# A change to a kernel

A Trainium2 kernel in raw Bass. Each change is traced through the code before it is run; then its result is given, and at the end why.

## The inputs

From the reference program:

~~~python
D_MODEL = 2048
BATCH = 1
SEQ = 512
DEPTH = 1
CHUNK = 64
N_MIXERS = 2
EPS = 1e-6
SSM_EXPAND = 2
D_INNER = SSM_EXPAND * D_MODEL
SSM_HEADDIM = 64
SSM_HEADS = D_INNER // SSM_HEADDIM
SSM_GROUPS = 8
SSM_HEADS_PER_GROUP = SSM_HEADS // SSM_GROUPS
SSM_STATE = 128
SSM_CONV = 4
SSD_CHUNK = CHUNK
CONV_DIM = D_INNER + 2 * SSM_GROUPS * SSM_STATE
SSM_IN = D_INNER + CONV_DIM + SSM_HEADS
DT_MIN = 1e-3
DT_MAX = 1e-1
POOL_EXPAND = 2
D_POOL = POOL_EXPAND * D_MODEL
POOL_WINDOWS = (2, 4, 8, 16)
POOL_GROUPS = len(POOL_WINDOWS)
POOL_GROUP_DIM = D_POOL // POOL_GROUPS
D_MIX = D_MODEL
D_RNN = D_MIX // 2
RNN_BLOCKS = 16
RNN_BLOCK = D_RNN // RNN_BLOCKS
CONV_WIDTH = 4
LRU_C = 8.0
MLA_HEADS = 8
QK_NOPE = 128
QK_ROPE = 64
V_HEAD = 128
D_ATT = MLA_HEADS * V_HEAD
Q_LORA = 512
KV_LORA = 512
ROPE_THETA = 10000.0
Q_BLOCK = 128
IN_SPLITS = (D_RNN, D_RNN, Q_LORA, KV_LORA, QK_ROPE, D_ATT)
D_IN = D_RNN + D_RNN + Q_LORA + KV_LORA + QK_ROPE + D_ATT
ADA_SCALE = 0.5
def setup_inputs(seed=0):
    out = dict(first_inputs(seed))
    for name, value in second_inputs(seed + 1).items():
        if name != "x":
            out[name + "_2"] = value
    return out
def setup_inputs(seed=0):
    import zlib
    import numpy as np
    out = dict(_drawn_inputs(seed))
    spreads = {}
    factors = {'ssm_conv_b': 5.634,
     'b_ada_2': 5.668,
     'conv_b_2': 8.0,
     'b_rg_a_2': 200.0,
     'b_rg_x_2': 64.0,
     'q_a_norm_2': 8.0,
     'w_uq_2': 3.723,
     'kv_a_norm_2': 8.0,
     'q_norm_nope_2': 8.0,
     'q_norm_rope_2': 8.0,
     'k_norm_nope_2': 8.0,
     'k_norm_rope_2': 8.0,
     'w_rg_a_2': 2.772}
    for name, (base, spread) in spreads.items():
        noise = np.random.default_rng([zlib.crc32(name.encode()), seed]).standard_normal(out[name].shape)
        drawn = base * np.exp(spread * noise) if base else spread * noise
        out[name] = __import__('jax').numpy.asarray(drawn.astype(out[name].dtype))
    for name, factor in factors.items():
        out[name] = (out[name] * factor).astype(out[name].dtype)
    return out
~~~

## The kernel

This version passes the check below. Parts that the changes do not touch are left out, as marked.

~~~python
from contextlib import ExitStack
import numpy as np
import concourse.bass as bass
from concourse import mybir
F32 = mybir.dt.float32
F32R = mybir.dt.float32r
I32 = mybir.dt.int32
ALU = mybir.AluOpType
ACT = mybir.ActivationFunctionType
AX_X = mybir.AxisListType.X
P = 128
SEQ = 512
NT = SEQ // P
# ... lines 14 to 35 left out
DT_UNITS = KB // UKT
# ... lines 37 to 39 left out
ROW_LN, ROW_QA, ROW_KVA = 96, 112, 116
ROW_NORM = 224
# ... lines 42 to 46 left out
ATT_HEADS = 8
NOPE, ROPE, VH = 128, 64, 128
QH = NOPE + ROPE
PAIRS = ATT_HEADS // 2
# ... lines 51 to 53 left out
SM_SCALE = float(QH) ** -0.5
SERIES_TO = 0.25
NEG = -1.0e30
TKT, TCOL = 2, 512
OUT1_UPP = D_INNER // P // TKT
OUT2_UPP = KB // TKT
OUT_PANELS = D // TCOL
# ... lines 61 to 65 left out
U_GA = U_QKV + QKV_PANELS * UPP
U_KR = U_GA + GA_PANELS * UPP
U_PAIR = U_KR + DT_UNITS
U_OUT2 = U_PAIR + PAIRS * 4
U_END = U_OUT2 + OUT_PANELS * OUT2_UPP
# ... lines 71 to 77 stand in the diff
class Steps:
    def __init__(self, eng, sem):
        self.eng, self.sem, self.n, self.base = eng, sem, 0, 0
    def done(self, instruction):
        instruction.then_inc(self.sem, 1)
        self.n += 1
    def wait(self, behind=0):
        self.eng.wait_ge(self.sem, self.base + (self.n - behind))
    def enter(self, g, per):
        self.base = (g - 1) * per
        self.first = self.n
    def leave(self, times, per):
        assert self.n - self.first == per, (self.n - self.first, per)
        self.n = self.first + times * per
        self.base = 0
def columns(ap, start, size):
    return ap[:, bass.ds(start, size)]
def build_program(nc, x, ln_g, final_g, ssm_w_in, ssm_conv_w, ssm_conv_b, ssm_dt_bias, ssm_a_log, ssm_d,
                  ssm_norm_g, ssm_w_out, c_2, positions_2, w_ada_2, b_ada_2, w_in_2, conv_w_2, conv_b_2,
                  w_rg_a_2, b_rg_a_2, w_rg_x_2, b_rg_x_2, lru_lambda_2, q_a_norm_2, w_uq_2, kv_a_norm_2,
                  w_ukv_2, q_norm_nope_2, q_norm_rope_2, k_norm_nope_2, k_norm_rope_2, w_out_2, inv_freq, out):
    ctx = ExitStack()
    with ctx:
        sem_names = {}
        def sem(name):
            assert name not in sem_names
            sem_names[name] = ctx.enter_context(nc.semaphore(name))
            return sem_names[name]
        def sb(name, shape, dt=F32, scope=ctx):
            return scope.enter_context(nc.sbuf_tensor(name, shape, dt))
# ... lines 108 to 112 left out
        ps = ctx.enter_context(nc.psum_tensor("ps", [P, 8, 512], F32))
# ... lines 114 to 116 left out
        ident = sb("ident", [P, P])
# ... lines 118 to 122 left out
        rsq, rskv, krs = small[:, 12:16], small[:, 16:20], small[:, 20:24]
# ... lines 124 to 172 left out
        rope_t = sb("rope_t", [P, 2, NT, ROPE // 2])
# ... lines 174 to 178 left out
        x1p = sb("x1p", [P, NT, TCOL], F32, scope_o)
# ... lines 180 to 192 left out
        scope_a = ExitStack()
        c_hi = sb("c_hi", [P, 2 * LORA_KB, SEQ], F32R, scope_a)
        c_lo = sb("c_lo", [P, 2 * LORA_KB, SEQ], F32R, scope_a)
        q_tok = sb("q_tok", [P, NT, 2, QH], F32, scope_a)
        kv_tok = sb("kv_tok", [P, NT, 2, NOPE + VH], F32, scope_a)
        sqt = sb("sqt", [P, NT, 2, QH], F32, scope_a)
        prob = sb("prob", [P, 2, SEQ], F32, scope_a)
        pt = sb("pt", [P, NT, SEQ], F32, scope_a)
        qt = sb("qt", [P, 2, SEQ], F32, scope_a)
        kt = sb("kt", [P, 2, SEQ], F32, scope_a)
        qpt = sb("qpt", [P, SEQ], F32, scope_a)
        kpt = sb("kpt", [P, SEQ], F32, scope_a)
        vt = sb("vt", [P, NT, 2, VH], F32, scope_a)
# ... lines 206 to 212 stand in the diff
        sm = sb("sm", [P, 4, 8], F32, scope_a)
        scope_a.close()
        scope_z = ExitStack()
        y2_hi = sb("y2_hi", [P, KB, SEQ], F32R, scope_z)
        y2_lo = sb("y2_lo", [P, KB, SEQ], F32R, scope_z)
        xo = sb("xo", [P, NT, TCOL], F32, scope_z)
        oo = sb("oo", [P, NT, TCOL], F32, scope_z)
# ... lines 220 to 231 left out
        invf = sb("invf", [P, ROPE // 2], F32, scope_e2)
# ... lines 233 to 251 left out
        unit_used = sem("unit_used")
# ... lines 253 to 334 left out
        gains_landed = sem("gains_landed")
# ... lines 336 to 345 left out
        kpe_turned = sem("kpe_turned")
        kpt_ready = sem("kpt_ready")
        q_read = sem("q_read")
        kv_read = sem("kv_read")
        sq_ready = sem("sq_ready")
# ... lines 351 to 358 stand in the diff
        max_ready = sem("max_ready")
        exp_ready = sem("exp_ready")
        prob_ready = sem("prob_ready")
        prob_turned = sem("prob_turned")
        pt_ready = sem("pt_ready")
        head_summed = sem("head_summed")
        head_read = sem("head_read")
        ga_tanh_ready = sem("ga_tanh_ready")
# ... lines 367 to 384 left out
        def walk(eng, body, steps=None, per=0):
            body(0, False, True)
            with eng.Fori(1, GROUPS) as g:
                if steps:
                    steps.enter(g, per)
                body(g, True, True)
            if steps:
                steps.leave(GROUPS - 1, per)
            body(GROUPS, True, False)
        @block.sync
        def _(sp):
            sp.wait_ge(rows_zeroed, 1)
            def rows(start, ap):
                t, r = divmod(start, P)
                n = ap.shape[0]
# ... lines 400 to 416 left out
            sp.dma_start(bias_b[:], ssm_dt_bias[0].partition_broadcast(P)).then_inc(small_landed, 16)
            sp.dma_start(alog_b[:], ssm_a_log[0].partition_broadcast(P)).then_inc(small_landed, 16)
# ... lines 419 to 423 left out
            sp.wait_ge(unit_used, DT_UNITS)
            sp.wait_ge(cs_stored, 16)
            def body(g, prev, cur):
                if not cur:
                    return
                for u in range(GU):
# ... lines 430 to 442 left out
                    wait = sp.snap(g * GU + u + DT_UNITS - RING + 1) if prev else u + DT_UNITS - RING + 1
                    loads = [(to, rows_, sp.snap(at) if prev else at, n) for to, rows_, at, n in loads]
                    sp.wait_ge(lo_ready, wait)
                    for to, rows_, at, n in loads:
                        sp.dma_start(to, rows_[:, :, bass.ds(at, n)]).then_inc(raw_landed[s], 16)
# ... lines 448 to 463 left out
            sp.sem_inc(x1_free, 16)
            with sp.Fori(0, OUT_PANELS) as i:
                at = sp.snap(i * TCOL)
                for u in range(OUT1_UPP):
# ... lines 468 to 470 left out
                    if u == OUT1_UPP // 2:
                        n = sp.snap(i * 16 + 16)
                        sp.wait_ge(x1_free, n)
                        sp.dma_start(x1p[:], x_tok[:, :, bass.ds(at, TCOL)]).then_inc(x_in_landed, 16)
# ... lines 475 to 482 left out
            sp.wait_ge(unit_used, U_RNN)
            sp.wait_ge(x1_free, 16 * (OUT_PANELS + 1))
            sp.dma_start(gateb[:], b_ada_2[0, 2 * D:].partition_broadcast(P)).then_inc(gateb_landed, 16)
# ... lines 486 to 488 left out
            sp.dma_start(fgb[:], final_g.partition_broadcast(P)).then_inc(fgb_landed, 16)
            sp.dma_start(rt_i[:], positions_2[0].rearrange("(t p) -> p t", p=P),
                         allow_slow_non_contiguous=True).then_inc(rope_in_landed, 16)
            sp.dma_start(invf[:], inv_freq.partition_broadcast(P)).then_inc(rope_in_landed, 16)
# ... lines 493 to 524 left out
            def out2_rest(i):
# ... lines 526 to 529 left out
                sp.dma_start(xo[:], x1n_tok[:, :, bass.ds(at, TCOL)]).then_inc(xo_landed, 16)
                out2_units(i, range(RING, OUT2_UPP))
            out2_units(0, range(RING))
            sp.wait_ge(unit_used, U_OUT2)
            sp.wait_ge(head_read, ATT_HEADS)
            sp.sem_inc(xo_free, 1)
# ... lines 536 to 540 left out
        def _(pool):
# ... lines 542 to 558 left out
            pool.sem_inc(consts_made, 1)
# ... lines 560 to 563 left out
            def load_cs(g, c):
                src = cs_rows[bass.ds(g * HPG, HPG), c * Q:(c + 1) * Q]
                pool.dma_start(csb[:, c % 2, :, :], src.partition_broadcast(P)).then_inc(csb_landed[c % 2], 16)
            load_cs(0, 0)
            load_cs(0, 1)
            pool.sem_inc(yt_free, 1)
            def body(g, prev, cur):
                gp = g - 1
                if prev:
# ... lines 573 to 575 left out
                    if cur:
# ... lines 577 to 579 left out
                if cur:
                    pool.wait_ge(ada_used, g * KB + KB)
                    pool.dma_start(columns(ada_part, g * ADA_COLS, ADA_COLS), ada_acc[:]).then_inc(ada_stored, 16)
                if prev:
# ... lines 584 to 595 left out
                    pool.sem_inc(yt_free, 1)
            walk(pool, body, st, 2 * GB)
            pool.wait_ge(unit_used, U_OUT1)
# ... lines 599 to 607 left out
            pool.sem_inc(gates_free, 1)
            with pool.Fori(0, RNN_BLOCKS) as j:
                pool.wait_ge(gates_free, j + 1)
                for kind, w in enumerate((w_rg_a_2, w_rg_x_2)):
                    for h in range(2):
                        pool.dma_start(wblk[h * 64:(h + 1) * 64, kind, h * 64:(h + 1) * 64],
                                       w[0, bass.ds(j * 2 + h, 1), :, :].rearrange("o i j -> (o i) j")
# ... lines 615 to 629 stand in the diff
            for t in range(NT):
                act.wait_ge(x_landed[t], 16)
                if t:
                    act.wait_ge(xss_ready, t)
# ... lines 634 to 638 left out
            nc.scalar.activation(th_c[:], cols[:, ROW_C:ROW_C + KB], ACT.Tanh, scale=0.5
                                 ).then_inc(c_tanh_ready, 1)
            def hi(g, u):
# ... lines 642 to 646 left out
                else:
                    act.wait_ge(raw_landed[s], (g * 7 + 1 + 2 + u // RING + u // (3 * UPP)) * 16)
                    act.wait_ge(unit_used, before - RING + 1)
                    n = UNIT
                nc.scalar.activation(w_hi[:, s, 0:n], w_raw[:, s, 0:n], ACT.Copy).then_inc(hi_ready, 1)
            for u in range(DT_UNITS):
                hi(None, u)
            for kb in range(KB):
                act.wait_ge(x_turned, kb + 1)
                nc.scalar.activation(hn_hi[:, kb, :], ps[:, kb % 8, :], ACT.Copy,
                                     scale=cols[:, ROW_LN + kb:ROW_LN + kb + 1]).then_inc(hn_hi_ready, 1)
            act.wait_ge(dt_abs_ready, 1)
            nc.scalar.activation(dtv[1][:], dtv[1][:], ACT.Exp, scale=-1.0)
# ... lines 660 to 664 left out
            def take_raw(g, j):
                act.wait_ge(unit_used, g * GU + (j + 1) * UPP + DT_UNITS)
# ... lines 667 to 669 left out
                nc.scalar.activation(xraw[:, 2 * j:2 * j + 2, 3:], ps[:, b:b + 2, :], ACT.Copy
# ... lines 671 to 679 left out
            def z_tanh(g, j):
                act.wait_ge(unit_used, g * GU + (4 + j) * UPP + DT_UNITS)
# ... lines 682 to 706 left out
            def split_hi(unit, slot, landed):
                act.wait_ge(raw_landed[slot], landed * 16)
                act.wait_ge(unit_used, unit - RING + 1)
                nc.scalar.activation(w_hi[:, slot, :], w_raw[:, slot, :], ACT.Copy).then_inc(hi_ready, 1)
            act.wait_ge(yt_free, GROUPS + 1)
            act.wait_ge(unit_used, U_OUT1)
# ... lines 713 to 716 left out
            for b in range(D_INNER // P):
# ... lines 718 to 720 left out
                nc.scalar.activation(y_hi[:, b, :], y_in[:, j % 2, b % 2, :], ACT.Copy,
                                     scale=cols[:, ROW_NORM + b:ROW_NORM + b + 1]).then_inc(y_hi_ready, 1)
            with act.Fori(0, OUT_PANELS) as i:
# ... lines 724 to 727 left out
                act.dma_start(x1_tok[:, :, bass.ds(i * TCOL, TCOL)], x1p[:]).then_inc(x1_free, 16)
# ... lines 729 to 747 left out
            nc.scalar.activation(le[1][:], le[1][:], ACT.Exp, scale=-1.0).then_inc(lru_exp_ready, 1)
            act.wait_ge(angles_ready, 1)
            for k in range(2):
                nc.scalar.activation(rope_t[:, k, :, :], ra[1 - k][:], ACT.Sin).then_inc(rope_ready, 1)
            act.wait_ge(x1n_stored, 16 * NT)
            act.wait_ge(xh_ready, NT)
            def panels(part, unit, count, dst, lru=None):
                fb = part * 8
                with act.Fori(0, count) as i:
                    for u in range(UPP):
                        if u == UPP - 1:
                            act.wait_ge(f_bank_done, i + (part * 4 + 1))
                            nc.scalar.activation(dst[:, bass.ds(i * 2, 1), :], ps[:, 0:1, :], ACT.Copy
                                                 ).then_inc(f_bank_freed, 1)
                            act.wait_ge(unit_used, i * UPP + (unit + UPP))
                            nc.scalar.activation(dst[:, bass.ds(i * 2 + 1, 1), :], ps[:, 1:2, :], ACT.Copy
# ... lines 764 to 768 left out
                        if u == 1:
                            act.wait_ge(gates_summed, i + (lru + 1))
                            nc.scalar.activation(lt[1][:], ps[:, 4, :], ACT.Tanh, bias=lc[:, 5:6], scale=0.5)
                            nc.scalar.activation(lt[2][:], ps[:, 5, :], ACT.Tanh, bias=lc[:, 6:7], scale=0.5
                                                 ).then_inc(gates_free, 1)
                            nc.scalar.activation(lt[3][:], gr[:, bass.ds(j, 1), :].rearrange("p o n -> p (o n)"),
                                                 ACT.Tanh, scale=0.5).then_inc(gates_ready, 1)
# ... lines 776 to 785 left out
            for u in range(RING):
                split_hi(U_PAIR + u, u, landed_before(U_PAIR) + 1)
            act.wait_ge(rnn_done, RNN_BLOCKS)
            act.wait_ge(unit_used, U_PAIR)
# ... lines 790 to 794 left out
            for b in range(2 * LORA_KB):
                at = ROW_QA + b
                nc.scalar.activation(c_hi[:, b, :], qkvc[:, b, :], ACT.Copy, scale=cols[:, at:at + 1]
                                     ).then_inc(c_hi_ready, 1)
            act.wait_ge(kr_ready, 1)
# ... lines 800 to 814 stand in the diff
                            act.wait_ge(prob_turned, gp * 8 + k - 1)
# ... lines 816 to 835 stand in the diff
            pair(PAIRS, True, False)
            act.wait_ge(head_read, ATT_HEADS)
            act.wait_ge(unit_used, U_OUT2)
            for b in range(KB):
                src = xr[:, b, :] if b < 8 else ga[:, b - 8, :]
                nc.scalar.activation(y2_hi[:, b, :], src, ACT.Copy).then_inc(y2_hi_ready, 1)
            def out2_panel(i, last):
# ... lines 843 to 847 left out
                act.dma_start(out_tok[:, :, bass.ds(i * TCOL, TCOL)], oo[:]).then_inc(out_stored, 16)
            with act.Fori(0, OUT_PANELS - 1) as i:
# ... lines 850 to 853 left out
        def _(dve):
# ... lines 855 to 858 left out
            st.done(nc.vector.reciprocal(xrs[:], xrs[:]))
# ... lines 860 to 876 left out
            for kb in range(KB):
                dve.wait_ge(hn_hi_ready, kb + 1)
                nc.vector.scalar_tensor_tensor(hn_lo[:, kb, :], ps[:, kb % 8, :],
                                               cols[:, ROW_LN + kb:ROW_LN + kb + 1],
                                               hn_hi[:, kb, :].bitcast(F32), ALU.mult, ALU.subtract
                                               ).then_inc(hn_lo_ready, 1)
            def lo(g, u):
# ... lines 884 to 886 left out
                nc.vector.tensor_tensor(w_lo[:, s, 0:n], w_raw[:, s, 0:n], w_hi[:, s, 0:n].bitcast(F32),
                                        ALU.subtract).then_inc(lo_ready, 1)
# ... lines 889 to 891 left out
            dve.wait_ge(unit_used, DT_UNITS)
# ... lines 893 to 934 left out
            def ada_rows(g, k):
# ... lines 936 to 943 left out
                ins = nc.vector.scalar_tensor_tensor(ada_acc[:], ada_raw[:, k % 2, :], silu_c[:, k:k + 1],
                                                     ada_acc[:], ALU.mult, ALU.add)
                ins.then_inc(ada_used, 1)
# ... lines 947 to 975 left out
            def chunk_prepare(gp, c):
# ... lines 977 to 982 left out
                for r in range(HPG):
                    ins = nc.vector.tensor_scalar(seg[:, r, :], csb[:, s, r, :], cs[:, r:r + 1], 0.0,
                                                  ALU.subtract, ALU.min)
                ins.then_inc(seg_ready, 1)
# ... lines 987 to 1019 left out
            def chunk_skip(gp, c):
# ... lines 1021 to 1023 left out
                for b in range(GB):
                    ins = nc.vector.scalar_tensor_tensor(
                        yt[:, b, c * Q:(c + 1) * Q], xst[:, b, c * Q:(c + 1) * Q], gd[:, b:b + 1],
                        ps[:, 7, b * P:(b + 1) * P], ALU.mult, ALU.add)
                ins.then_inc(yt_ready, 1)
# ... lines 1029 to 1061 left out
            def split_lo(unit, slot):
                dve.wait_ge(hi_ready, unit + 1)
                nc.vector.tensor_tensor(w_lo[:, slot, :], w_raw[:, slot, :], w_hi[:, slot, :].bitcast(F32),
                                        ALU.subtract).then_inc(lo_ready, 1)
# ... lines 1066 to 1070 left out
            nc.vector.reciprocal(yrs, yrs).then_inc(yrs_ready, 1)
            dve.wait_ge(yrs_ready, 1)
            dve.sem_inc(d_bank_freed, NT)
# ... lines 1074 to 1081 left out
            with dve.Fori(0, OUT_PANELS) as i:
                for u in range(OUT1_UPP):
                    if u == OUT1_UPP - 1:
                        dve.wait_ge(x_in_landed, i * 16 + 16)
                        for t in range(NT):
                            if t < NT - 1:
                                dve.wait_ge(d_bank_done, i * (NT - 1) + t + 1)
                            else:
                                dve.wait_ge(unit_used, i * OUT1_UPP + (U_OUT1 + OUT1_UPP))
# ... lines 1091 to 1110 left out
            for j in range(D // 512):
                at = slice(j * 512, (j + 1) * 512)
                ins = nc.vector.tensor_tensor(gateb[:, at], gateb[:, at], ps[:, j, :], ALU.add)
            ins.then_inc(ada_cols_ready, 1)
# ... lines 1115 to 1118 left out
            for kb in range(KB + 1):
# ... lines 1120 to 1124 left out
                if kb:
                    dve.wait_ge(h_hi_ready, kb)
                    at = slice((kb - 1) % 4 * SEQ, ((kb - 1) % 4 + 1) * SEQ)
                    nc.vector.tensor_tensor(h_lo[:, kb - 1, :], adab[:, at], h_hi[:, kb - 1, :].bitcast(F32),
                                            ALU.subtract).then_inc(h_lo_ready, 1)
            dve.sem_inc(f_bank_freed, 2)
# ... lines 1131 to 1200 left out
            def lru_conv(xb, j):
# ... lines 1202 to 1204 left out
                for k in (2, 1, 0):
                    off = TAPS - 1 - k
                    st.wait()
                    ins = nc.vector.scalar_tensor_tensor(lt[0][:, off:], xb[:, 0:SEQ - off], lc[:, k:k + 1],
# ... lines 1209 to 1211 left out
                ins.then_inc(xc_ready, 1)
            def lru_logs(gb, n):
# ... lines 1214 to 1232 left out
                nc.vector.tensor_tensor(lt[4][:], lt[4][:], lt[5][:], ALU.subtract).then_inc(var_ready, 1)
# ... lines 1234 to 1244 left out
            for u in range(RING):
                split_lo(U_PAIR + u, u)
            for b in range(2 * LORA_KB):
                dve.wait_ge(c_hi_ready, b + 1)
                at = ROW_QA + b
                nc.vector.scalar_tensor_tensor(c_lo[:, b, :], qkvc[:, b, :], cols[:, at:at + 1],
                                               c_hi[:, b, :].bitcast(F32), ALU.mult, ALU.subtract
                                               ).then_inc(c_lo_ready, 1)
            dve.wait_ge(unit_used, U_PAIR)
            nc.vector.tensor_copy(kr_tok[:], ps[:, 0:NT, 0:ROPE]).then_inc(kr_ready, 1)
            dve.wait_ge(kr_squared, 1)
            st.done(nc.vector.tensor_reduce(krs, sqt[:, :, 0, 0:ROPE], AX_X, ALU.add))
            st.wait()
            st.done(mean_eps(krs, krs, ROPE))
# ... lines 1259 to 1261 left out
            dve.sem_inc(latent_var_ready, 1)
            dve.wait_ge(latent_std_ready, 1)
            st.done(nc.vector.reciprocal(small[:, 12:24], small[:, 12:24]))
            st.wait()
            def rotate(dst, src, shape):
                cos, sin = (rope_t[:, k, :, :] for k in range(2))
                temps = [a[:] for a in rt]
                if len(shape) == 3:
                    temps = [a[:, :, 0, :] for a in rt]
                else:
                    cos, sin = (a.unsqueeze(2).broadcast_to(shape) for a in (cos, sin))
                lo_, hi_ = src[..., 0:ROPE // 2], src[..., ROPE // 2:ROPE]
                for a, (h_, c_) in zip(temps, ((lo_, cos), (hi_, sin), (lo_, sin), (hi_, cos))):
                    st.done(nc.vector.tensor_tensor(a, h_, c_, ALU.mult))
                st.wait()
                for d in dst:
                    st.done(nc.vector.tensor_tensor(d[..., 0:ROPE // 2], temps[0], temps[1], ALU.subtract))
                    last = nc.vector.tensor_tensor(d[..., ROPE // 2:ROPE], temps[2], temps[3], ALU.add)
                    if d is not dst[-1]:
                        st.done(last)
                return last
            dve.wait_ge(gains_landed, 64)
            st.done(nc.vector.tensor_tensor(kr_tok[:], kr_tok[:], krs.unsqueeze(2).broadcast_to([P, NT, ROPE]),
# ... lines 1285 to 1291 stand in the diff
            nc.vector.tensor_copy(kpt[:], ps[:, 5, :]).then_inc(kpt_ready, 1)
# ... lines 1293 to 1304 stand in the diff
                        dve.wait_ge(ga_tanh_ready, g)
                        st.done(nc.vector.scalar_tensor_tensor(gth[:], gth[:], 1.0, ga[:, bass.ds(gp * 2, 2), :],
                                                               ALU.add, ALU.mult))
                    if prev and k < 8:
# ... lines 1309 to 1314 left out
                    if prev and 1 <= k < 9:
                        j = k - 1
                        n = (j % 4 + 1) * P
                        dve.wait_ge(exp_ready, gp * 8 + j + 1)
                        st.done(nc.vector.reciprocal(sm[:, 3, j:j + 1], sm[:, 2, j:j + 1]))
# ... lines 1320 to 1322 left out
                    if prev and k == 8:
                        head_out(gp, 0)
                    if prev and k >= 3:
# ... lines 1326 to 1331 left out
                                              ps[:, 6, 0:(qb + 1) * P].rearrange("p (k q) -> p k q", q=P)
                                              ).then_inc(pt_ready, 1)
                    if cur and k == 4:
                        dve.wait_ge(sq_ready, g * 2 + 1)
                        st.done(nc.vector.tensor_reduce(nrm[:, 0, :, :], sqt[:, :, :, 0:NOPE], AX_X, ALU.add))
# ... lines 1337 to 1348 stand in the diff
                        st.wait()
# ... lines 1350 to 1385 stand in the diff
                pair(g, True, True)
            st.leave(PAIRS - 1, PAIR_STEPS)
            pair(PAIRS, True, False)
            for b in range(KB):
                src = xr[:, b, :] if b < 8 else ga[:, b - 8, :]
                dve.wait_ge(y2_hi_ready, b + 1)
                nc.vector.tensor_tensor(y2_lo[:, b, :], src, y2_hi[:, b, :].bitcast(F32), ALU.subtract
                                        ).then_inc(y2_lo_ready, 1)
            dve.sem_inc(z_bank_freed, NT)
            dve.wait_ge(y2_lo_ready, KB)
            dve.sem_inc(out_stored, 16)
            def out2_panel(i, last):
                for u in range(OUT2_UPP):
                    if u == OUT2_UPP - 1:
                        dve.wait_ge(xo_landed, i * 16 + 16)
                        dve.wait_ge(out_stored, i * 16 + 16)
                        for t in range(NT):
                            if t < NT - 1:
                                dve.wait_ge(z_bank_done, i * (NT - 1) + t + 1)
                            else:
                                dve.wait_ge(unit_used, i * OUT2_UPP + (U_OUT2 + OUT2_UPP))
                            nc.vector.tensor_tensor(oo[:, t, :], ps[:, t, :], gateb[:, bass.ds(i * TCOL, TCOL)],
# ... lines 1408 to 1411 left out
                        dve.sem_inc(xo_free, 1)
                    if not last or u < OUT2_UPP - RING:
                        split_lo(i * OUT2_UPP + (U_OUT2 + RING + u), u % RING)
            with dve.Fori(0, OUT_PANELS - 1) as i:
# ... lines 1416 to 1418 left out
        def _(pe):
            pe.wait_ge(consts_made, 1)
            for kb in range(KB):
# ... lines 1422 to 1425 left out
                if kb == 6:
                    pe.wait_ge(small_landed, SMALL * 16)
                    for t in range(4):
                        mm = nc.tensor.transpose(ps[:, 7, t * P:(t + 1) * P], vrows[:, t, :], ident[:])
# ... lines 1430 to 1434 left out
                for t in range(NT):
                    mm = nc.tensor.transpose(ps[:, kb % 8, t * P:(t + 1) * P], xt[:, t, kb * P:(kb + 1) * P], ident[:])
# ... lines 1437 to 1441 left out
            for u in range(DT_UNITS):
# ... lines 1443 to 1451 left out
                mm.then_inc(unit_used, 1)
# ... lines 1453 to 1461 left out
            def project(g, u):
# ... lines 1463 to 1477 left out
                mm.then_inc(unit_used, 1)
# ... lines 1479 to 1520 left out
            def tok_unit(unit_wait, slot, n, lhs, kb0, first, last, freed=None, done=None):
# ... lines 1522 to 1533 left out
                mm.then_inc(unit_used, 1)
# ... lines 1535 to 1559 left out
            for kb in range(KB):
                if kb >= 4:
                    pe.wait_ge(h_mod_ready, kb - 3)
                for t in range(NT):
                    mm = nc.tensor.transpose(ps[:, 4 + kb % 4, t * P:(t + 1) * P], xh[:, t, kb * P:(kb + 1) * P],
                                             ident[:])
                mm.then_inc(h_turned, 1)
            pe.wait_ge(h_lo_ready, KB)
            def panels(part, unit, count, lru=None):
                with pe.Fori(0, count) as i:
                    for u in range(UPP):
# ... lines 1571 to 1581 left out
                        mm.then_inc(unit_used, 1)
# ... lines 1583 to 1595 left out
            for u in range(DT_UNITS):
                pe.wait_ge(lo_ready, U_KR + u + 1)
                for k in range(UKT):
                    kb = u * UKT + k
                    for t in range(NT):
                        w = [unit_ap(r, u, ROPE)[:, k, :] for r in (w_hi, w_lo)]
                        mm = three(ps[:, t, 0:ROPE], h_hi[:, kb, t * P:(t + 1) * P],
                                   h_lo[:, kb, t * P:(t + 1) * P], *w, kb == 0, kb == KB - 1)
                mm.then_inc(unit_used, 1)
# ... lines 1605 to 1608 left out
                        mm = nc.tensor.matmul(ps[:, 4, part * NT + t:part * NT + t + 1], pt[:, b, t * P:(t + 1) * P],
                                              ones[:, 0:1], start=b == 0, stop=b == LORA_KB - 1)
                mm.then_inc(latent_summed, 1)
            pe.wait_ge(kpe_ready, 1)
            for t in range(NT):
# ... lines 1614 to 1619 stand in the diff
            def score(gp, k):
                h, qb = divmod(k, NT)
                n = (qb + 1) * P
                at = slice(qb * P, n)
                out_ = ps[:, 4 + k % 2, 0:n]
                if k >= 2:
                    pe.wait_ge(exp_ready, gp * 8 + k - 1)
                nc.tensor.matmul(out_, qt[:, h, at], kt[:, h, 0:n], start=True, stop=False)
                rows = slice(h * ROPE, (h + 1) * ROPE)
                nc.tensor.matmul(out_, qpt[rows, at], kpt[rows, 0:n], start=False, stop=False)
                nc.tensor.matmul(ps[:, 4 + k % 2, qb * P:n], ident[:], maskn[:], start=False, stop=True
                                 ).then_inc(scored, 1)
            def turn_prob(gp, j):
# ... lines 1633 to 1636 left out
                for kb in range(qb + 1):
                    mm = nc.tensor.transpose(ps[:, 6, kb * P:(kb + 1) * P], prob[:, j % 2, kb * P:(kb + 1) * P],
                                             ident[:])
                mm.then_inc(prob_turned, 1)
            def head_sum(gp, h):
                pe.wait_ge(pt_ready, gp * 8 + 4 * h + 4)
                if h:
                    pe.wait_ge(head_read, gp * 2 + 1)
                for kb in range(NT):
                    mm = nc.tensor.matmul(ps[:, 7, kb * P:], vt[:, kb, h, :], pt[:, kb, kb * P:],
                                          start=kb == 0, stop=kb == NT - 1)
                mm.then_inc(head_summed, 1)
            def pair(g, prev, cur):
                gp = g - 1
                if prev:
                    pe.wait_ge(qk_ready, g)
                    pe.wait_ge(v_ready, g)
                for k in range(10):
                    if cur and k < 4:
                        half = k % 2
                        if k == 2:
                            pe.wait_ge(q_read, g + 1)
                        if k < 2:
                            tok_unit(g * 4 + (U_PAIR + k + 1), k, 2 * QH, (c_hi, c_lo), half * TKT, half == 0, half == 1)
                        else:
                            tok_unit(g * 4 + (U_PAIR + k + 1), k, TCOL, (c_hi, c_lo), LORA_KB + half * TKT,
                                     half == 0, half == 1)
                    if prev and k < 8:
                        score(gp, k)
                    if prev and k == 7:
# ... lines 1667 to 1688 stand in the diff
            pair(PAIRS, True, False)
            with pe.Fori(0, OUT_PANELS) as i:
                for u in range(OUT2_UPP):
                    pe.wait_ge(y2_lo_ready, (u + 1) * TKT)
                    tok_unit(i * OUT2_UPP + (U_OUT2 + u + 1), u % RING, TCOL, (y2_hi, y2_lo), u * TKT,
                             u == 0, u == OUT2_UPP - 1,
                             lambda t: pe.wait_ge(z_bank_freed, i * NT + t + 1), z_bank_done)
_INS = ["x", "ln_g", "final_g", "ssm_w_in", "ssm_conv_w", "ssm_conv_b", "ssm_dt_bias", "ssm_a_log", "ssm_d",
        "ssm_norm_g", "ssm_w_out", "c_2", "positions_2", "w_ada_2", "b_ada_2", "w_in_2", "conv_w_2", "conv_b_2",
        "w_rg_a_2", "b_rg_a_2", "w_rg_x_2", "b_rg_x_2", "lru_lambda_2", "q_a_norm_2", "w_uq_2", "kv_a_norm_2",
        "w_ukv_2", "q_norm_nope_2", "q_norm_rope_2", "k_norm_nope_2", "k_norm_rope_2", "w_out_2"]
def kernel(**inputs):
# ... lines 1701 to 1704 left out
    steps = np.arange(0, ROPE, 2, dtype=np.float32) / np.float32(ROPE)
    arrays["in_inv_freq_dram"] = (np.float32(1.0) / np.power(np.float32(10000.0), steps)).astype(np.float32)
    args = [nc.dram_tensor(name, a.shape, mybir.dt.from_np(a.dtype), kind="ExternalInput").ap()
# ... lines 1708 to 1712 left out
~~~

## The check

Each version is built for the chip and then run in the instruction-level simulator with its race detector on. The run must end, and the outputs must be finite and agree with the reference within bounds. A version can fail by a data race, a semaphore race, a deadlock, NaN or inf, wrong values, a read of memory that it has not written, or a refusal by the build. The simulator fills memory that was never written with NaN and refuses most reads of bytes that still belong to an earlier tile.

## Change 1, to the kernel above

~~~diff
--- before.py
+++ after.py
@@ -71,7 +71,7 @@
 def landed_before(unit):
     return L_OUT1 + (unit - U_OUT1) // RING
 LRU_STEPS = 18
-PAIR_STEPS = 35
+PAIR_STEPS = 21
 ROUND = 1.5 * 2 ** 23
 PI32 = 3.1415925
 TURN = (6.28125, 2.0 ** -9 - 2.0 ** -16, 2 * np.pi - 6.28125 - 2.0 ** -9 + 2.0 ** -16)
@@ -206,7 +206,8 @@
         qpe = sb("qpe", [P, NT, 2, ROPE], F32, scope_a)
         rt = [sb(f"rt{i}", [P, NT, 2, ROPE // 2], F32, scope_a) for i in range(4)]
         kr_tok = sb("kr_tok", [P, NT, ROPE], F32, scope_a)
-        gain_b = sb("gain_b", [P, 2 * NOPE + 2 * ROPE], F32, scope_a)
+        gain_b = sb("gain_b", [P, 2 * ROPE], F32, scope_a)
+        gain_c = sb("gain_c", [P, 2], F32, scope_a)
         maskn = sb("maskn", [P, P], F32, scope_a)
         gth = sb("gth", [P, 2, SEQ], F32, scope_a)
         nrm = sb("nrm", [P, 3, NT, 2], F32, scope_a)
@@ -351,8 +352,10 @@
         q_reduced = sem("q_reduced")
         nrm_ready = sem("nrm_ready")
         nrm_std_ready = sem("nrm_std_ready")
-        tok_ready = sem("tok_ready")
+        nope_normed = sem("nope_normed")
+        rope_turned = sem("rope_turned")
         pair_turned = sem("pair_turned")
+        pe_turned = sem("pe_turned")
         qk_ready = sem("qk_ready")
         v_ready = sem("v_ready")
         scored = sem("scored")
@@ -615,15 +618,39 @@
                                        ).then_inc(wblk_landed, 16)
             pool.wait_ge(unit_used, U_PAIR)
             pool.wait_ge(rnn_done, RNN_BLOCKS)
-            at = 0
-            for gain in (q_norm_nope_2, k_norm_nope_2, q_norm_rope_2, k_norm_rope_2):
-                n = gain.shape[1]
-                pool.dma_start(gain_b[:, at:at + n], gain[0].partition_broadcast(P)).then_inc(gains_landed, 16)
-                at += n
+            for k, gain in enumerate((q_norm_nope_2, k_norm_nope_2)):
+                pool.dma_start(gain_c[:, k:k + 1], gain[0].rearrange("(c o) -> c o", o=1)).then_inc(gains_landed, 16)
+            for k, gain in enumerate((q_norm_rope_2, k_norm_rope_2)):
+                pool.dma_start(gain_b[:, k * ROPE:(k + 1) * ROPE], gain[0].partition_broadcast(P)
+                               ).then_inc(gains_landed, 16)
             st.done(nc.gpsimd.memset(maskn[:], 0.0))
             st.wait()
             nc.gpsimd.affine_select(out=maskn[:], in_=maskn[:], compare_op=ALU.is_ge, fill=NEG, base=0,
                                     pattern=[[-1, P]], channel_multiplier=1).then_inc(mask_ready, 1)
+            pool.wait_ge(gains_landed, 64)
+            pool.wait_ge(kpe_turned, 1)
+            with pool.Fori(0, PAIRS) as g:
+                st.enter(g + 1, 6)
+                pool.wait_ge(nrm_std_ready, g + 1)
+                pool.wait_ge(nope_normed, g * 2 + 1)
+                qr = q_tok[:, :, :, NOPE:].rearrange("p t h n -> p (t h) n")
+                st.done(nc.gpsimd.tensor_tensor(
+                    qr, qr, nrm[:, 1, :, :].rearrange("p t h -> p (t h)").unsqueeze(2).broadcast_to(
+                        [P, 2 * NT, ROPE]), ALU.mult))
+                st.wait()
+                st.done(nc.gpsimd.tensor_tensor(
+                    qr, qr, gain_b[:, 0:ROPE].unsqueeze(1).broadcast_to([P, 2 * NT, ROPE]), ALU.mult))
+                st.wait()
+                cos, sin = (rope_t[:, k, :, :].unsqueeze(2).broadcast_to([P, NT, 2, ROPE // 2]) for k in range(2))
+                lo_, hi_ = (q_tok[:, :, :, NOPE + k * ROPE // 2:NOPE + (k + 1) * ROPE // 2] for k in range(2))
+                for a, (h_, c_) in zip(rt, ((lo_, cos), (hi_, sin), (lo_, sin), (hi_, cos))):
+                    st.done(nc.gpsimd.tensor_tensor(a[:], h_, c_, ALU.mult))
+                st.wait()
+                pool.wait_ge(pe_turned, g + 1)
+                nc.gpsimd.tensor_tensor(qpe[:, :, :, 0:ROPE // 2], rt[0][:], rt[1][:], ALU.subtract)
+                nc.gpsimd.tensor_tensor(qpe[:, :, :, ROPE // 2:], rt[2][:], rt[3][:], ALU.add
+                                        ).then_inc(rope_turned, 1)
+            st.leave(PAIRS, 6)
         @block.scalar
         def _(act):
             st = Steps(act, act_step)
@@ -800,15 +827,25 @@
             nc.scalar.activation(sqt[:, :, 0, 0:ROPE], kr_tok[:], ACT.Square).then_inc(kr_squared, 1)
             act.wait_ge(latent_var_ready, 1)
             nc.scalar.activation(small[:, 12:24], small[:, 12:24], ACT.Sqrt).then_inc(latent_std_ready, 1)
+            act.wait_ge(gains_landed, 64)
             def pair(g, prev, cur):
                 gp = g - 1
-                for k in range(10):
+                for k in range(8):
+                    if cur and k in (2, 4):
+                        to, n, r = (q_tok, 2 * QH, rsq) if k == 2 else (kv_tok, TCOL, rskv)
+                        act.wait_ge(unit_used, g * 4 + (U_PAIR + k))
+                        if k == 4 and prev:
+                            act.wait_ge(v_ready, g)
+                        for t in range(NT):
+                            ins = nc.scalar.activation(to[:, t, :, :].rearrange("p h n -> p (h n)"), ps[:, t, 0:n],
+                                                       ACT.Copy, scale=r[:, t:t + 1])
+                        ins.then_inc(q_read if k == 2 else kv_read, 1)
                     if cur and k < 4:
                         split_hi(g * 4 + (U_PAIR + RING + k), k, g + (landed_before(U_PAIR) + 2))
                     if prev and k == 0:
                         nc.scalar.activation(gth[:], ga[:, bass.ds(gp * 2, 2), :], ACT.Tanh, scale=0.5
                                              ).then_inc(ga_tanh_ready, 1)
-                    if prev and k < 8:
+                    if prev:
                         n = (k % 4 + 1) * P
                         act.wait_ge(max_ready, gp * 8 + k + 1)
                         if k >= 2:
@@ -816,20 +853,23 @@
                         nc.scalar.activation(prob[:, k % 2, 0:n], ps[:, 4 + k % 2, 0:n], ACT.Exp,
                                              bias=sm[:, 1, k:k + 1], scale=SM_SCALE,
                                              accum_out=sm[:, 2, k:k + 1]).then_inc(exp_ready, 1)
-                    if cur and k == 3:
+                    if cur and k == 2:
                         act.wait_ge(q_read, g + 1)
                         nc.scalar.activation(sqt[:], q_tok[:], ACT.Square).then_inc(sq_ready, 1)
-                    if cur and k == 6:
+                    if cur and k == 4:
                         act.wait_ge(kv_read, g + 1)
                         act.wait_ge(q_reduced, g + 1)
                         nc.scalar.activation(sqt[:, :, :, 0:NOPE], kv_tok[:, :, :, 0:NOPE], ACT.Square
                                              ).then_inc(sq_ready, 1)
-                    if cur and k == 7:
+                    if cur and k == 5:
                         act.wait_ge(nrm_ready, g + 1)
                         nc.scalar.activation(nrm[:], nrm[:], ACT.Sqrt).then_inc(nrm_std_ready, 1)
                 if cur:
                     act.wait_ge(pair_turned, g + 1)
-                    nc.scalar.activation(vt[:], kv_tok[:, :, :, NOPE:], ACT.Copy).then_inc(v_ready, 1)
+                    nc.scalar.activation(qt[:], ps[:, 0:2, :], ACT.Copy, scale=gain_c[:, 0:1])
+                    nc.scalar.activation(kt[:], ps[:, 2:4, :], ACT.Copy, scale=gain_c[:, 1:2])
+                    act.wait_ge(pe_turned, g + 2)
+                    nc.scalar.activation(qpt[:], ps[:, 4, :], ACT.Copy).then_inc(qk_ready, 1)
             pair(0, False, True)
             with act.Fori(1, PAIRS) as g:
                 pair(g, True, True)
@@ -1285,7 +1325,7 @@
                                             ALU.mult))
             st.wait()
             st.done(nc.vector.tensor_tensor(kr_tok[:], kr_tok[:],
-                                            gain_b[:, 320:384].unsqueeze(1).broadcast_to([P, NT, ROPE]), ALU.mult))
+                                            gain_b[:, ROPE:].unsqueeze(1).broadcast_to([P, NT, ROPE]), ALU.mult))
             st.wait()
             rotate([qpe[:, :, 0, :], qpe[:, :, 1, :]], kr_tok[:], [P, NT, ROPE // 2]).then_inc(kpe_ready, 1)
             dve.wait_ge(kpe_turned, 1)
@@ -1293,12 +1333,6 @@
             def pair(g, prev, cur):
                 gp = g - 1
                 for k in range(11):
-                    if cur and k == 2:
-                        dve.wait_ge(unit_used, g * 4 + (U_PAIR + 2))
-                        for t in range(NT):
-                            ins = nc.vector.tensor_scalar(q_tok[:, t, :, :].rearrange("p h n -> p (h n)"),
-                                                          ps[:, t, 0:2 * QH], rsq[:, t:t + 1], None, ALU.mult)
-                        ins.then_inc(q_read, 1)
                     if cur and k < 4:
                         split_lo(g * 4 + (U_PAIR + RING + k), k)
                     if prev and k == 1:
@@ -1337,12 +1371,6 @@
                         nc.vector.tensor_reduce(nrm[:, 1, :, :], sqt[:, :, :, NOPE:], AX_X, ALU.add
                                                 ).then_inc(q_reduced, 1)
                     if cur and k == 5:
-                        dve.wait_ge(unit_used, g * 4 + (U_PAIR + 4))
-                        for t in range(NT):
-                            ins = nc.vector.tensor_scalar(kv_tok[:, t, :, :].rearrange("p h n -> p (h n)"),
-                                                          ps[:, t, :], rskv[:, t:t + 1], None, ALU.mult)
-                        ins.then_inc(kv_read, 1)
-                    if cur and k == 7:
                         dve.wait_ge(sq_ready, g * 2 + 2)
                         dve.wait_ge(q_reduced, g + 1)
                         st.done(nc.vector.tensor_reduce(nrm[:, 2, :, :], sqt[:, :, :, 0:NOPE], AX_X, ALU.add))
@@ -1350,36 +1378,26 @@
                         st.done(mean_eps(nrm[:, 0, :, :], nrm[:, 0, :, :], NOPE))
                         st.done(mean_eps(nrm[:, 1, :, :], nrm[:, 1, :, :], ROPE))
                         mean_eps(nrm[:, 2, :, :], nrm[:, 2, :, :], NOPE).then_inc(nrm_ready, 1)
-                    if cur and k == 8:
-                        norm_pair(g)
+                    if cur and k == 6:
+                        dve.wait_ge(nrm_std_ready, g + 1)
+                        nc.vector.reciprocal(nrm[:], nrm[:]).then_inc(nope_normed, 1)
+                        dve.wait_ge(nope_normed, g * 2 + 1)
+                        for k_, a in ((0, q_tok), (2, kv_tok)):
+                            v_ = a[:, :, :, 0:NOPE].rearrange("p t h n -> p (t h) n")
+                            ins = nc.vector.tensor_tensor(
+                                v_, v_, nrm[:, k_, :, :].rearrange("p t h -> p (t h)").unsqueeze(2).broadcast_to(
+                                    [P, 2 * NT, NOPE]), ALU.mult)
+                        ins.then_inc(nope_normed, 1)
                 if prev:
                     head_out(gp, 1)
                 if cur:
-                    dve.wait_ge(pair_turned, g + 1)
-                    st.done(nc.vector.tensor_copy(qt[:], ps[:, 4:6, :]))
-                    st.done(nc.vector.tensor_copy(kt[:], ps[:, 6:8, :]))
-                    nc.vector.tensor_copy(qpt[:], ps[:, 0, :]).then_inc(qk_ready, 1)
+                    dve.wait_ge(kv_read, g + 1)
+                    nc.vector.tensor_copy(vt[:], kv_tok[:, :, :, NOPE:]).then_inc(v_ready, 1)
             def head_out(gp, h):
                 dve.wait_ge(head_summed, gp * 2 + h + 1)
                 nc.vector.scalar_tensor_tensor(ga[:, bass.ds(gp * 2 + h, 1), :].rearrange("p o n -> p (o n)"),
                                                ps[:, 7, :], 0.5, gth[:, h, :], ALU.mult, ALU.mult
                                                ).then_inc(head_read, 1)
-            def norm_pair(g):
-                dve.wait_ge(nrm_std_ready, g + 1)
-                st.done(nc.vector.reciprocal(nrm[:], nrm[:]))
-                st.wait()
-                parts = ((q_tok, 0, NOPE, 0, 0), (q_tok, NOPE, ROPE, 1, 2 * NOPE), (kv_tok, 0, NOPE, 2, NOPE))
-                views = [a[:, :, :, at:at + n].rearrange("p t h n -> p (t h) n") for a, at, n, _, _ in parts]
-                for v_, (_, _, n, k, _) in zip(views, parts):
-                    st.done(nc.vector.tensor_tensor(
-                        v_, v_, nrm[:, k, :, :].rearrange("p t h -> p (t h)").unsqueeze(2).broadcast_to([P, 2 * NT, n]),
-                        ALU.mult))
-                for at, (v_, (_, _, n, _, gain)) in enumerate(zip(views, parts)):
-                    st.wait(2)
-                    st.done(nc.vector.tensor_tensor(
-                        v_, v_, gain_b[:, gain:gain + n].unsqueeze(1).broadcast_to([P, 2 * NT, n]), ALU.mult))
-                st.wait()
-                rotate([qpe[:]], q_tok[:, :, :, NOPE:], [P, NT, 2, ROPE // 2]).then_inc(tok_ready, 1)
             pair(0, False, True)
             with dve.Fori(1, PAIRS) as g:
                 st.enter(g, PAIR_STEPS)
@@ -1614,6 +1632,7 @@
                 mm = nc.tensor.transpose(ps[:, 5, t * P:(t + 1) * P], qpe[:, t, :, :].rearrange("p h n -> p (h n)"),
                                          ident[:])
             mm.then_inc(kpe_turned, 1)
+            pe.sem_inc(pe_turned, 1)
             pe.wait_ge(kpt_ready, 1)
             pe.wait_ge(c_lo_ready, 2 * LORA_KB)
             pe.wait_ge(mask_ready, 1)
@@ -1667,22 +1686,24 @@
                         head_sum(gp, 0)
                     if prev and k >= 2:
                         turn_prob(gp, k - 2)
+                if cur:
+                    pe.wait_ge(nope_normed, g * 2 + 2)
+                    for h in range(2):
+                        for t in range(NT):
+                            at = slice(t * P, (t + 1) * P)
+                            nc.tensor.transpose(ps[:, h, at], q_tok[:, t, h, 0:NOPE], ident[:])
+                            mm = nc.tensor.transpose(ps[:, 2 + h, at], kv_tok[:, t, h, 0:NOPE], ident[:])
+                    mm.then_inc(pair_turned, 1)
                 if prev:
                     head_sum(gp, 1)
                 if cur:
-                    pe.wait_ge(tok_ready, g + 1)
-                    pe.wait_ge(kv_read, g + 1)
+                    pe.wait_ge(rope_turned, g + 1)
                     if prev:
-                        pe.wait_ge(head_read, g * 2)
-                    for h in range(2):
-                        for t in range(NT):
-                            at = slice(t * P, (t + 1) * P)
-                            nc.tensor.transpose(ps[:, 4 + h, at], q_tok[:, t, h, 0:NOPE], ident[:])
-                            nc.tensor.transpose(ps[:, 6 + h, at], kv_tok[:, t, h, 0:NOPE], ident[:])
+                        pe.wait_ge(exp_ready, g * 8)
                     for t in range(NT):
-                        mm = nc.tensor.transpose(ps[:, 0, t * P:(t + 1) * P],
+                        mm = nc.tensor.transpose(ps[:, 4, t * P:(t + 1) * P],
                                                  qpe[:, t, :, :].rearrange("p h n -> p (h n)"), ident[:])
-                    mm.then_inc(pair_turned, 1)
+                    mm.then_inc(pe_turned, 1)
             pair(0, False, True)
             with pe.Fori(1, PAIRS) as g:
                 pair(g, True, True)
~~~

### Trace

1. Hunks in order.
 - `PAIR_STEPS` 35 → 21.
 - `gain_b` shrinks to 2*ROPE columns and `gain_c` [P, 2] is new.
 - `tok_ready` goes; `nope_normed`, `rope_turned` and `pe_turned` arrive.
 - Pool: new gain loads, and a `Fori` doing the q rope work (`q_tok`, `nrm`, `rt`, `qpe`).
 - ACT: evacuates q and kv from banks 0-3, squares earlier, and at the tail copies `qt`, `kt`, `qpt`.
 - DVE: loses both evacuations, `norm_pair` and the tail copies; gains the nope norm at k 6 and the `vt` copy.
 - PE: `pe_turned` seed; nope transposes move to banks 0-3 before `head_sum(gp, 1)`, qpe transposes to bank 4; `pe.wait_ge(head_read, g * 2)` is gone.

2. Step counts. `norm_pair` held 1 reciprocal, 3 + 3 multiplies, 4 rotate products and 1 subtract, so 12. Two tail copies used `st.done`. 35 - 14 = 21. In Pool, `st.enter(g + 1, 6)` gives base g*6, and the body counts 1 + 1 + 4 = 6, matching `leave(PAIRS, 6)`. Both agree.

3. Gains. Four DMAs of 16 make 64; ACT, DVE and Pool wait for 64. k_norm_rope now sits in columns 64 to 127, which `gain_b[:, ROPE:]` reads. The nope gains lie one per partition and scale the transposed tiles, whose partitions are the nope index. The values are right. Pool operands are all in SBUF, so the Trainium skill's ban on Pool and PSUM (page on PSUM) is not touched.

4. Pool loop, g = 0. It waits for `nrm_std_ready` 1 and `nope_normed` 1 (the reciprocal). It writes columns from NOPE up in `q_tok`, while DVE writes columns 0 to NOPE: disjoint. `pool.wait_ge(kpe_turned, 1)` protects `rt` and `qpe` from the k rotation. Writing `qpe` waits for `pe_turned` 1, the seed, with `kpe_turned` already covering the reads. For g = 1, `pe_turned` 2 means the pair 0 transposes finished. Does trip 1 overwrite `rt` too early? `nrm_std_ready` 2 follows pair 1 units, which follow `qk_ready` 1, `pe_turned` 2 and `rope_turned` 1. Ordered.

5. Banks 0-3. The q units finish at `unit_used` U_PAIR + 4g + 2, ACT evacuates and raises `q_read`, and PE waits for it at k 2. The kv units end at + 4 and ACT raises `kv_read`. The nope transposes wait for `nope_normed` 2g + 2, which follows `nrm_std_ready`, the second square and that evacuation. The next pair's units wait for `qk_ready`, raised after the `qt` and `kt` reads in ACT's FIFO. Clear.

6. Bank 4. qpe transposes wait for `exp_ready` g*8, so scores 6 and 7 are consumed. `score(gp, 0)` of the next pair comes behind `qk_ready`. With g = 0 the earlier latent sums in bank 4 were read before `kpe_ready`.

7. `q_tok`, `kv_tok`, `vt`. ACT overwrites `q_tok` after `pair_turned` and `pe_turned` of the pair before. It overwrites `kv_tok` after `v_ready` g. DVE writes `vt` after `head_out(gp, 1)`, whose wait on `head_summed` covers the matmuls that read it. These hold.

8. Deadlock, middle trip g = 2. ACT at k 2 needs units 1 and 2; PE at k 2 needs `q_read`, which ACT issues before `split_hi` of k 2. ACT at k 4 waits for `q_reduced`, which DVE raises at its k 4, needing only exps up to index 3. DVE at k 5 needs the second square, already ahead in ACT. ACT at k 5 needs `nrm_ready`, from DVE k 5. DVE at k 6 needs the square root, from ACT k 5. PE's tail needs `nope_normed`, then `pt_ready` from DVE k 10. No cycle.

9. Now the removed `pe.wait_ge(head_read, g * 2)`. It covered bank 7 and everything that hung on `pair_turned`. Bank 7 first: `head_sum(gp, 0)` in the next pair waits for `v_ready` g at the pair's start, and the DVE `vt` copy is behind `head_out(gp - 1, 1)` in DVE's FIFO. Bank 7 remains ordered.

10. What else leaned on it? `gth`. ACT writes it at k 0: `nc.scalar.activation(gth[:], ga[...], ACT.Tanh, scale=0.5)`, with no wait of its own. DVE's `head_out(gp, 1)` reads `gth[:, h, :]` in the previous pair's tail. Formerly `head_read` g*2 preceded `pair_turned` g + 1, for which ACT waited at its tail.

11. Middle trip: ACT pair(2) at k 0 runs `split_hi` first, waiting for `unit_used` U_PAIR + 9, i.e. PE's first unit of pair 2. PE reached it after `v_ready` 2, behind `head_out(0, 1)` on DVE. So the trips with `cur` true are ordered.

12. Last trip, `pair(PAIRS, True, False)` with PAIRS = 4. `cur` is false, so k 0 has neither `split_hi` nor evacuation; the first instruction is the `gth` tanh. What has ACT waited for? At the tail of pair(3): `pair_turned` 4 and `pe_turned` 5. `pair_turned` 4 follows `nope_normed` 8, DVE k 6. `pe_turned` 5 follows `rope_turned` 4 (Pool, from the same DVE k 6), ACT's own `exp_ready` 24, and PE's earlier `head_sum(2, 1)`. None follows DVE's `head_out(2, 1)`.

13. That DVE instruction waits for `head_summed` 6 and reads `gth[:, 1, :]`. ACT may finish its `qpt` copy and start writing all of `gth` for pair 3 while DVE is still reading. `head_read` 6 is raised after that read, yet ACT consults it only at `act.wait_ge(head_read, ATT_HEADS)`, after the pair. `v_ready` 4 is not awaited by ACT in the last trip before the tanh. The engines run on their own streams and synchronise only by semaphores, as the Trainium skill's big-picture page says. The read and the write of `gth` are unordered.

14. Weighing: counts, banks, values and waits elsewhere agree. The one fault is the write-after-read on `gth` between ACT in the final pair and DVE's `head_out(2, 1)`, opened by dropping the `head_read` wait; it is unordered on every schedule, whether or not timing makes it bite. The forecast is a data race reported on `gth`.

Verdict before the run: it fails with a data race (chance of passing: 6 in 100).

### Result

The version failed with a data race.

~~~text
RaceCondition: Single-core race (core 0)
WRITE(gth) without proper synchronization with prior op READ(gth) which is DVE instruction #1976, but this WRITE is only synchronized with DVE instructions through #1975.
Prior Instruction I-4150 : DVE TensorScalarPtr out=[dt.float32@ga_set:R[DVE_tmp_4148][[4096, 128], [1, 512]]] in=[dt.float32@ps_set+3584:[[4096, 128], [1, 512]], 0.5, dt.float32@gth_set+512:[[1024, 128], [1, 512]]] op0=AluOpType.mult reverse0=False op1=AluOpType.mult reverse1=False apply_transpose=False is_tensor_scalar_addr=False is_scalar_tensor_tensor=True is_tensor_tensor_scan=False negate_second_output=False  update:S[head_read]++1
Current Instruction I-2252 : ACT Activation out=[dt.float32@gth_set:[[1024, 128], [1, 1024]]] in=[dt.float32@ga_set+3072:[[4096, 128], [1, 1024]], 0, 0.5, 0] func=ActivationFunctionType.Tanh  update:S[ga_tanh_ready]++1
~~~

## Trying a fix

Steps 12 and 13 found this. The WRITE on `gth_set`, with input `ga_set+3072`, is ACT's tanh for `gp` 3, at k 0 of `pair(PAIRS, True, False)`. The READ on `gth_set+512` is `head_out(2, 1)`, DVE #1976; ACT is ordered only through #1975. ACT must see `head_read` 6 first.

~~~diff
--- before.py
+++ after.py
@@ -844,4 +844,5 @@
                         split_hi(g * 4 + (U_PAIR + RING + k), k, g + (landed_before(U_PAIR) + 2))
                     if prev and k == 0:
+                        act.wait_ge(head_read, gp * 2)
                         nc.scalar.activation(gth[:], ga[:, bass.ds(gp * 2, 2), :], ACT.Tanh, scale=0.5
                                              ).then_inc(ga_tanh_ready, 1)
~~~

The count before pair `gp` is `gp * 2`: 0, 2, 4 and then 6, so the tanh follows every earlier `head_out`. The next increment needs this tanh through `ga_tanh_ready`, so it is ordered after the wait. `head_out(gp - 1, 1)` needs only exponentials and transposes of the trip already behind ACT, so no cycle appears. The new early transposes keep their own waits. What remains is a fault behind this one, or one in left-out lines. Chance of passing: 87 in 100.

The patched version passed the check.

The run confirms that the `head_read` wait ends the reported race and that the order the change keeps passes; the patched version was not run on a chip. It cures the fault. It puts back the order that the passing kernel had between DVE's `head_out(2, 1)` and the last trip's tanh, and leaves the moved transposes where the change put them; step 11's order already held the middle trips. "ACT must see `head_read` 6 first" is too narrow: `v_ready` 4, raised behind that read on DVE, would order it too.

## Why change 1 failed

A buffer may be rewritten only after a wait that covers its last read on another engine; the Trainium skill's overview page makes unsynchronised access by independent engines a real hazard. In the passing kernel PE waited `pe.wait_ge(head_read, g * 2)`, 6 at g = 3, before the transposes that raise `pair_turned` 4, and ACT waited for that. A chip could read overwritten gates (not run).

The trace in hindsight. Steps 10 to 13 decided it: they follow `gth` from the removed `head_read` wait into the last trip, and they hold. The recounts hold too: 35 - 14 = 21 steps, `nope_normed` 8, `exp_ready` 24, `head_summed` 6. Step 6's words that the latent sums "were read before `kpe_ready`" rest partly on left-out lines. The patched version, which keeps the remaining new order, settles in the checker the doubts about banks 0 to 4, bank 7 and deadlock.

To carry over. When a wait on one engine is removed or its block moved, list every buffer that other engines had ordered through any semaphore raised after it, and run the peeled last trip, where the waits guarded by `cur` vanish.
